# A change to a kernel

A Trainium2 kernel in raw Bass. Each change is traced through the code before it is run; then its result is given, and at the end why.

## The inputs

From the reference program:

~~~python
D_MODEL = 1024
BATCH = 1
SEQ = 512
DEPTH = 2
N_MIXERS = 3
GRID_W = 64
EPS = 1e-6
N_HEADS = 16
HEAD_DIM = D_MODEL // N_HEADS
N_KV_HEADS = 4
Q_BLOCK = 128
ROPE_THETA = 10000.0
HY_ORDER = 2
HY_EMB_DIM = 33
HY_FILTER_WIDTH = 64
HY_FAST_DECAY = 0.3
HY_SLOW_DECAY = 1.5
HY_TARGET = 1e-2
S5_GROUP = 16
S5_GROUPS = D_MODEL // S5_GROUP
S5_STATE = 64
S5_DT_MIN = 1e-3
S5_DT_MAX = 1e-1
D_FF = 2816
DEPTH_2 = 1
HEAD_DIM_2 = 64
N_HEADS_SWA = D_MODEL // (2 * HEAD_DIM_2)
N_KV_SWA = max(1, N_HEADS_SWA // 4)
N_HEADS_FOX = D_MODEL // (2 * HEAD_DIM_2)
WINDOW = 128
BLOCK = 128
D_FF_2 = ((8 * D_MODEL // 3 + 127) // 128) * 128
CONV_WIDTH = 3
NEG = -1e30
Q_A = N_HEADS_SWA * HEAD_DIM_2
KV_A = N_KV_SWA * HEAD_DIM_2
Q_B = N_HEADS_FOX * HEAD_DIM_2
F_B = N_HEADS_FOX
D_IN = Q_A + 2 * KV_A + 3 * Q_B + F_B
D_MIX = Q_A + Q_B
_drawn_inputs = setup_inputs
def setup_inputs(seed=0):
    out = dict(first_inputs(seed))
    for name, value in second_inputs(seed + 1).items():
        if name != "x":
            out[name + "_2"] = value
    return out
def setup_inputs(seed=0):
    import zlib
    import numpy as np
    out = dict(_drawn_inputs(seed))
    spreads = {}
    factors = {'norm1_g': 4.119,
     'norm2_g': 6.176,
     'final_g': 2.676,
     'attn_q_gain': 8.0,
     'attn_k_gain': 8.0,
     'hy_conv_b': 4.703,
     'hy_f_b1': 4.968,
     'hy_f_b2': 3.024,
     'hy_f_freq': 8.0,
     'ffn_conv_b': 8.0,
     'g_attn_2': 6.253,
     'sinks_2': 198.89,
     'g_mlp_2': 3.548,
     'conv_b_2': 8.0}
    for name, (base, spread) in spreads.items():
        noise = np.random.default_rng([zlib.crc32(name.encode()), seed]).standard_normal(out[name].shape)
        drawn = base * np.exp(spread * noise) if base else spread * noise
        out[name] = __import__('jax').numpy.asarray(drawn.astype(out[name].dtype))
    for name, factor in factors.items():
        out[name] = (out[name] * factor).astype(out[name].dtype)
    return out
~~~

## The kernel

This version passes the check below. Parts that the changes do not touch are left out, as marked.

~~~python
import math
import concourse.bass as bass
import numpy as np
from concourse import mybir
from concourse.alu_op_type import AluOpType as ALU
F32 = mybir.dt.float32
F32R = mybir.dt.float32r
ACT = mybir.ActivationFunctionType
AX = mybir.AxisListType
P = 128
L = 512
D = 1024
KT = D // P
LT = L // P
# ... lines 15 to 28 left out
ORDERS = 2
EMB = 33
FW = 64
# ... lines 32 to 51 left out
VECTOR_ROWS = _at
PT_TILES = -(-VECTOR_ROWS // P)
# ... lines 54 to 98 left out
def build_program(nc, A, C, out):
    CONST0 = 16512
    X0 = CONST0 + 8192
    HH0 = X0 + KT * L * 4
    HL0 = HH0 + KT * L * 4
    UNIT = 2 * KT * P
    RAW0 = HL0 + KT * L * 4
    HI0 = RAW0 + 2 * UNIT * 4
    LO0 = HI0 + 2 * UNIT * 4
    AREA = LO0 + 2 * UNIT * 4
# ... lines 109 to 111 left out
    def at(name, offset, shape, dt=F32):
        return nc.alloc_sbuf_tensor_at(name, shape, dt, offset=offset)
    def sizeof(shape):
        return 4 * int(np.prod(shape[1:]))
    def region(start, *wanted):
        made = []
        for name, shape, dt in wanted:
            made.append(at(name, start, shape, dt))
            start += (sizeof(shape) + 31) // 32 * 32
            assert start <= TOP, name
        return made
    (ident, ones, eps_col, vec, mod, gsc, silu_c, head_mean, swap_m, gain_cols, fcols, rms_cols, rstd_cols,
     mxs, nmx, sums, recs, es, bf_col, sink_b, nrm_cols) = region(
        CONST0,
        ("ident", [P, P], F32), ("ones_col", [P, 2], F32), ("eps_col", [P, 1], F32),
        ("vec", [P, VECTOR_ROWS], F32), ("mod", [P, 3, 6 * KT], F32), ("gsc", [P, 3, 2, KT], F32),
        ("silu_c", [P, 2, KT], F32), ("head_mean", [P, 2], F32), ("swap_m", [P, P], F32),
        ("gain_cols", [P, 2], F32), ("fcols", [FW, 3], F32), ("rms_cols", [P, 2, 8], F32),
# ... lines 130 to 132 left out
    x = at("x_res", X0, [P, KT, L])
    hh = at("h_hi", HH0, [P, KT, L], F32R)
    hl = at("h_lo", HL0, [P, KT, L], F32R)
    raw = [at(f"w_raw{i}", RAW0 + i * UNIT * 4, [P, UNIT]) for i in range(2)]
    whi = [at(f"w_hi{i}", HI0 + i * UNIT * 4, [P, UNIT], F32R) for i in range(2)]
    wlo = [at(f"w_lo{i}", LO0 + i * UNIT * 4, [P, UNIT], F32R) for i in range(2)]
    ada_raw = [at(f"ada_raw{i}", ADA0 + i * TRIPLE * 4, [P, TRIPLE]) for i in range(2)]
# ... lines 140 to 154 stand in the diff
        ("dif_h", [P, LT, 512], F32R), ("dif_l", [P, LT, 512], F32R))
    assert AREA + 65536 <= ADA0
    arg, turns = region(AREA + 32768, ("sin_arg", [FW, L], F32), ("sin_turns", [FW, L], F32))
    x_rows = at("x_rows", HH0, [P, LT, D])
    NORM0 = AREA + 57344
    nsq, nt1, nacc = region(NORM0, ("norm_sq", [P, 2, 512], F32), ("norm_t", [P, 2, 512], F32),
                            ("norm_sum", [P, 512], F32))
    assert NORM0 + 10240 <= ADA0
    qh, kh, vh, rope, qsq, qf, qt = region(
        AREA, ("q_heads", [HD, HEADS, L], F32), ("k_heads", [HD, KV_HEADS, L], F32),
        ("v_rows", [P, LT, KV_HEADS * HD], F32), ("rope_sb", [P, 2, L], F32),
        ("q_sq", [P, 2, 512], F32), ("q_f", [P, 2, 512], F32), ("q_t", [P, 2, 512], F32))
    rx, = region(AREA + 61440, ("head_factors", [P, 2, 512], F32))
    assert AREA + 65536 <= ADA0
    probs1, = region(AREA + 45056, ("probs1", [P, 2, 512], F32))
    probsT1, = region(AREA + 49152, ("probsT1", [P, 2, LT, 512], F32))
    hid_h, hid_l, fc, fs, fh = region(
        AREA, ("hid_h", [P, FH, L], F32R), ("hid_l", [P, FH, L], F32R), ("conv_g", [P, 2, L], F32),
        ("silu_g", [P, 2, L], F32), ("hid_f", [P, 2, L], F32))
    fv, = region(AREA + 69632, ("conv_v", [P, 2, L], F32))
# ... lines 175 to 198 left out
    raw_done, hi_done, used = sem("raw_done"), sem("hi_done"), sem("units_used")
    ada_in = [sem("ada_in0"), sem("ada_in1")]
    ada_st, ada_mm, ada_ev = sem("ada_steps"), sem("ada_columns"), sem("ada_mods")
    prep = sems("prep", "small vecs consts x trans cols silu")
    sn = sems("sin", "pe chain act")
    fl = sems("filt", "in fb fbused fa as_ pm nmm nrec nbt nrow phi plo mhi mlo sp ev st")
    xs = sems("xload", "in pe ev")
    def load(sp, r, it, parts):
        if r >= 2:
            sp.wait_ge(raw_done, r - 1 + 2 * it)
        for dst, src in parts(raw[r % 2]):
            sp.dma_start(dst, src).then_inc(raw_in[r % 2], 16)
    def split_hi(act, r, s, it, n):
        act.wait_ge(raw_in[r % 2], 32 * (r // 2 + 1) + 32 * it)
        if s >= 2:
            act.wait_ge(used, s - 1 + 2 * it)
        nc.scalar.activation(whi[s % 2][:, :n], raw[r % 2][:, :n], ACT.Copy).then_inc(hi_done, 1)
    def split_lo(dve, r, s, it, n):
        dve.wait_ge(hi_done, s + 1 + 2 * it)
        nc.vector.tensor_tensor(wlo[s % 2][:, :n], raw[r % 2][:, :n], whi[s % 2][:, :n].bitcast(F32),
                                ALU.subtract).then_inc(raw_done, 1)
    def three_pass(out_ap, lhs, rhs, first, last, check=True):
# ... lines 221 to 234 left out
    def split_ahead(eng, split, n_units, r0, s0, n_el, nxt, body, take=2):
# ... lines 236 to 243 left out
    ring = {}
# ... lines 245 to 252 left out
        ring[name] = (r_at, s_at, n_el, units)
# ... lines 254 to 256 left out
        src = w.rearrange("(k p) n -> p k n", p=P)
# ... lines 258 to 266 left out
        src = w[half * FH * P:(half + 1) * FH * P, :].rearrange("(k p) n -> p k n", p=P)
# ... lines 268 to 305 left out
    def ada_step(dve, T, c, it):
        dve.wait_ge(ada_in[c % 2], 16 * (4 * T + c // 2 + 1) + 16 * it)
        dve.wait_ge(ada_st, 9 * T + 1 + c + 2 * it)
        which = T // 4
        s = silu_c[:, which, c:c + 1] if isinstance(it, int) else silu_c[:, which, bass.ds(c + 2 * it, 1)]
        nc.vector.scalar_tensor_tensor(ada_acc[:], ada_raw[c % 2][:], s, ada_acc[:], ALU.mult, ALU.add)\
          .then_inc(ada_st, 1)
    def ada_columns(pe, T):
        pe.wait_ge(ada_st, 9 * T + 9)
        for i in range(3 * KT):
            last = nc.tensor.matmul(bank[6][:, i:i + 1], ada_acc[:, i * P:(i + 1) * P], ones[:, 0:1], start=True, stop=True)
        last.then_inc(ada_mm, 1)
    def ada_mods(dve, T):
# ... lines 319 to 324 left out
        nc.vector.tensor_tensor(m, bank[6][:, 0:3 * KT], vec[:, bias:bias + 3 * KT], ALU.add).then_inc(ada_ev, 1)
        dve.wait_ge(ada_ev, 2 * T + 1)
        nc.vector.scalar_tensor_tensor(gsc[:, b, h, :], m[:, KT:2 * KT], 1.0, vec[:, gain:gain + KT],
                                       ALU.add, ALU.mult).then_inc(ada_ev, 1)
    vec_pieces = []
    for name, n in VECTORS:
# ... lines 331 to 335 left out
        while done < n:
            g = COL[name] + done
            take = min(n - done, P - g % P)
            vec_pieces.append((vec_raw[g % P:g % P + take, g // P, :], rows[done:done + take, :]))
# ... lines 340 to 343 left out
    SMALL = [(ident[:], C["identity"]), (head_mean[:], C["head_mean"]), (swap_m[:], C["swap"]),
# ... lines 345 to 348 left out
    FIRST = [(zt[:], C["pos_t"]), (fw1[:], A["hy_f_w1"][0]), (fw2[:], A["hy_f_w2"][0]),
             (fcols[:, 0:1], column("hy_f_b1")), (fcols[:, 1:2], column("hy_f_b2")), (fcols[:, 2:3], column("hy_f_freq"))]
    FILT = [(fw3[:], A["hy_f_w3"][0]), (decay[:], C["decay"].rearrange("(t p) d -> p t d", p=P))]
    def table_parts(table, part):
        src = C[table][part].rearrange("(t p) k -> p t k", p=P)
        def parts(slot):
            v = slot[:].rearrange("p (t k) -> p t k", t=LT)
# ... lines 356 to 384 stand in the diff
        nc.scalar.activation(silu_c[:].rearrange("p a k -> p (a k)"), vec[:, COL["c"]:COL["c"] + 2 * KT], ACT.Silu)\
          .then_inc(prep["silu"], 1)
    def sin_pe(pe):
        pe.wait_ge(prep["small"], 16 * len(FIRST))
        nc.tensor.matmul(bank[0][0:FW, :], fw1[:], zt[:], start=True, stop=True).then_inc(sn["pe"], 1)
        pe.wait_ge(sn["act"], 1)
        nc.tensor.matmul(bank[1][0:FW, :], fw2[:], a1[:], start=True, stop=True).then_inc(sn["pe"], 1)
    def sin_dve(dve):
        n = 0
        for i in range(2):
            dve.wait_ge(sn["pe"], i + 1)
            for step in range(6):
                if n:
                    dve.wait_ge(sn["chain"], n)
                if step == 0:
                    if i:
                        dve.wait_ge(sn["act"], i)
                    ins = nc.vector.tensor_scalar(arg[:], bank[i][0:FW, :], fcols[:, i:i + 1], fcols[:, 2:3], ALU.add, ALU.mult)
# ... lines 403 to 414 left out
    def sin_act(act):
        for i, dst in enumerate((a1, a2)):
            act.wait_ge(sn["chain"], 6 * (i + 1))
            nc.scalar.activation(dst[:], arg[:], ACT.Sin).then_inc(sn["act"], 1)
    fl_st = [sem("filt_stored0"), sem("filt_stored1")]
    GROUPS = 2 * ORDERS
    tab_done = sem("tk_tables")
    def tables_act(act, name, hi):
        r0 = ring[name][0]
        for part in range(2):
            act.wait_ge(raw_in[(r0 + part) % 2], 32 * ((r0 + part) // 2 + 1))
            nc.scalar.activation(hi[:, part], raw[(r0 + part) % 2][:].rearrange("p (t k) -> p t k", t=LT), ACT.Copy)\
              .then_inc(tab_done, 1)
    def tables_dve(dve, name, hi, lo, before):
        r0 = ring[name][0]
        for part in range(2):
            dve.wait_ge(tab_done, before + part + 1)
            nc.vector.tensor_tensor(lo[:, part], raw[(r0 + part) % 2][:].rearrange("p (t k) -> p t k", t=LT),
                                    hi[:, part].bitcast(F32), ALU.subtract).then_inc(raw_done, 1)
    def filt_mm(pe, n):
# ... lines 435 to 441 left out
        ins.then_inc(fl["fb"], 1)
    def norm_mm(pe, n):
        pe.wait_ge(fl["fa"], n + 1)
        if n >= LT and n % LT == 0:
            pe.wait_ge(fl["nrec"], 2 * (n // LT))
        for b in range(4):
            ins = nc.tensor.matmul(bank[7][:, b:b + 1], asum[:, n % 2, b * P:(b + 1) * P], ones[:, 0:1],
                                   start=(n % LT == 0 and b == 0), stop=(n % LT == LT - 1), skip_group_check=True)
        ins.then_inc(fl["nmm"], 1)
    def norm_row_mm(pe, g):
# ... lines 452 to 454 left out
        for b in range(4):
            ins = nc.tensor.transpose(bank[6][:, b * P:(b + 1) * P], nrm_cols[:, b:b + 1].broadcast_to([P, P]), ident[:])
        ins.then_inc(fl["nbt"], 1)
    def spectra_mm(pe, g, part, k):
        e = 8 * g + 4 * part + k
        if e >= 2:
            pe.wait_ge(fl["ev"], e - 1)
        src = ((sum_h, sum_l), (dif_h, dif_l))[part]
        for t in range(LT):
            if k == 0:
                pe.wait_ge(fl["mlo" if part else "plo"], LT * g + t + 1)
            ks = slice(k * P, (k + 1) * P)
            ins = three_pass(bank[4 + e % 2][:], (tk_h[:, part, t, ks], tk_l[:, part, t, ks]),
                             (src[0][:, t], src[1][:, t]), t == 0, t == LT - 1)
        ins.then_inc(fl["sp"], 1)
    def filter_pe(pe):
        pe.wait_ge(sn["act"], 2)
# ... lines 472 to 487 stand in the diff
        chain = [0]
        step = sem("filt_zero_row")
        def fb(n):
            g, t = divmod(n, LT)
            dve.wait_ge(fl["fb"], n + 1)
            if n >= 2:
                dve.wait_ge(fl["pm"], n - 1)
                dve.wait_ge(fl["as_"], n - 1)
            dec = decay[:, t, (g % 2) * 512:(g % 2) * 512 + 512]
            nc.vector.tensor_tensor(fwd[:, n % 2], bank[2 * (n % 2)][:], dec, ALU.mult)
            ins = nc.vector.tensor_tensor(bwd[:, n % 2], bank[2 * (n % 2) + 1][:], dec, ALU.mult)
            if t == 0:
                ins.then_inc(step, 1)
                chain[0] += 1
                dve.wait_ge(step, chain[0])
                ins = nc.vector.memset(bwd[0:1, n % 2, :], 0.0)
            ins.then_inc(fl["fbused"], 1)
        def asum_(n):
            dve.wait_ge(fl["as_"], n + 1)
            if n >= 2:
                dve.wait_ge(fl["nmm"], n - 1)
            nc.vector.tensor_tensor(asum[:, n % 2], afwd[:], abwd[:], ALU.add).then_inc(fl["fa"], 1)
        def lo(n, part):
            dve.wait_ge(fl["mhi" if part else "phi"], n + 1)
            src, h, l_ = ((sum_f, sum_h, sum_l), (dif_f, dif_h, dif_l))[part]
            nc.vector.tensor_tensor(l_[:, n % LT], src[:, n % LT], h[:, n % LT].bitcast(F32), ALU.subtract)\
              .then_inc(fl["mlo" if part else "plo"], 1)
# ... lines 515 to 519 left out
        def ev(g, part, k):
            e = 8 * g + 4 * part + k
            dve.wait_ge(fl["sp"], e + 1)
            dve.wait_ge(fl["nrow"], g + 1)
            if e >= 2:
                dve.wait_ge(fl_st[e % 2], 16 * (e // 2))
            nc.vector.tensor_tensor(spec_out[:, e % 2], bank[4 + e % 2][:], rn_row[:], ALU.mult).then_inc(fl["ev"], 1)
        dve.wait_ge(fl["in"], 32)
        for n in range(LT):
# ... lines 529 to 538 stand in the diff
            m = LT * (g + 1)
            more = g + 1 < GROUPS
# ... lines 541 to 572 stand in the diff
            if n:
                act.wait_ge(fl["fa"], n)
            nc.scalar.activation(afwd[:], fwd[:, n % 2], ACT.Abs)
            nc.scalar.activation(abwd[:], bwd[:, n % 2], ACT.Abs).then_inc(fl["as_"], 1)
        def hi(n, part):
            act.wait_ge(fl["pm"], n + 1)
            if n >= LT:
# ... lines 580 to 589 stand in the diff
            act.wait_ge(fl["nbt"], g + 1)
            if g:
                act.wait_ge(fl["ev"], 8 * g)
            nc.scalar.activation(rn_row[:], bank[6][:], ACT.Copy).then_inc(fl["nrow"], 1)
            if g + 1 < GROUPS:
                for t in range(LT):
# ... lines 596 to 598 left out
    def filter_pool(pool):
        for n in range(GROUPS * LT):
# ... lines 601 to 605 left out
            nc.gpsimd.tensor_tensor(sum_f[:, t], fwd[:, n % 2], bwd[:, n % 2], ALU.add)
            nc.gpsimd.tensor_tensor(dif_f[:, t], fwd[:, n % 2], bwd[:, n % 2], ALU.subtract).then_inc(fl["pm"], 1)
# ... lines 608 to 610 left out
    def filter_sp(sp):
        for e in range(8 * GROUPS):
            g, part, k = e // 8, e // 4 % 2, e % 4
            o, dh = divmod(g, 2)
            sp.wait_ge(fl["ev"], e + 1)
            sp.dma_start(spectra[o, 2 * dh:2 * dh + 2, :, k, part, :].rearrange("q p c -> p q c"),
                         spec_out[:, e % 2].rearrange("p (q c) -> p q c", q=2)).then_inc(fl_st[e % 2], 16)
    def xload_sp(sp):
        sp.wait_ge(fl["fbused"], GROUPS * LT)
        sp.dma_start(x_rows[:], A["x"][0].rearrange("(t p) d -> p t d", p=P)).then_inc(xs["in"], 16)
    def xload_pe(pe):
        pe.wait_ge(xs["in"], 16)
        for k in range(KT):
            if k >= 4:
                pe.wait_ge(xs["ev"], k - 3)
# ... lines 626 to 637 stand in the diff
    class Norm:
        def __init__(self, ready, scale, shift, mods, nxt=None):
            self.s = norm_sems
            self.late = (ring[nxt][0] + 1, ring[nxt][1] + 1, ring[nxt][2]) if nxt else None
            self.ready, self.scale, self.shift, self.mods = ready, scale, shift, mods
            self.a, self.b, self.m = KT * norm_count["norms"], norm_count["norms"], KT * norm_count["modulated"]
# ... lines 644 to 656 stand in the diff
              .then_inc(s["rt"], 1)
            if self.late:
                r, su, n_el = self.late
                split_hi(act, r, su, 0, n_el)
            if self.shift is not None:
# ... lines 662 to 676 stand in the diff
                nc.gpsimd.tensor_tensor(wlo[su % 2][:, :n_el], raw[r % 2][:, :n_el], whi[su % 2][:, :n_el].bitcast(F32),
                                        ALU.subtract).then_inc(raw_done, 1)
        def pe(self, pe):
            s = self.s
            pe.wait_ge(s["ac"], ADDS * (self.b + 1))
            for t, src in enumerate((nacc, nsq[:, 0], nsq[:, 1])):
                if t:
                    pe.wait_ge(s["sq"], self.a + KT - 2 + t)
                for b in range(LT):
                    ins = nc.tensor.matmul(bank[7][:, b:b + 1], src[:, b * P:(b + 1) * P], ones[:, 0:1],
                                           start=(t == 0 and b == 0), stop=(t == 2), skip_group_check=True)
            ins.then_inc(s["st"], 1)
            pe.wait_ge(s["rc"], self.b + 1)
            for b in range(LT):
                ins = nc.tensor.transpose(bank[6][:, b * P:(b + 1) * P], rstd_cols[:, 0, b:b + 1].broadcast_to([P, P]), ident[:])
            ins.then_inc(s["bc"], 1)
        def dve(self, dve):
# ... lines 694 to 699 left out
            dve.wait_ge(self.ready[0], self.ready[1] + KT)
            for t in range(KT + 1):
# ... lines 702 to 711 left out
                if t >= 1:
                    dve.wait_ge(s["hi"], self.m + t)
                    nc.vector.scalar_tensor_tensor(hl[:, t - 1], nt1[:, (t - 1) % 2], self.shift(t - 1),
                                                   hh[:, t - 1].bitcast(F32), ALU.add, ALU.subtract).then_inc(s["lo"], 1)
            if self.late:
                dve.wait_ge(raw_done, self.late[0] + 1)
    def mod_norm(ready, b, h, nxt=None):
        return Norm(ready, lambda t: gsc[:, b, h, t:t + 1],
                    lambda t: mod[:, b, h * 3 * KT + t:h * 3 * KT + t + 1], 2 * (2 * b + h) + 2, nxt)
# ... lines 721 to 725 left out
    rp_in, qk = sem("rope_in"), sems("qk", "h0 qf st sw t rt rc rx bc done vd rot")
    NQK = 2 * 5
    qkv_r, qkv_s = ring["qkv"][0], ring["qkv"][1]
# ... lines 729 to 739 left out
    def project_pair(pe, s, dsts, ready):
        w = slot_w(s)
        for k in range(KT):
            pe.wait_ge(ready[0], ready[1] + k + 1)
# ... lines 744 to 757 left out
    def qkv_pe(pe, norm):
        def stat(T):
# ... lines 760 to 765 left out
            ins.then_inc(qk["st"], 1)
# ... lines 767 to 775 left out
rx[:, T % 2, b * P:(b + 1) * P], ident[:])
            ins.then_inc(qk["bc"], 1)
        for i in range(6):
            pe.wait_ge(raw_done, qkv_r + i + 1)
            if i < 5:
                for h in range(2):
# ... lines 782 to 788 left out
                    elif T > 1:
                        project(qkv_s + i, h, bank[T % 4][:]).then_inc(used if h else qk["h0"], 1)
# ... lines 791 to 812 left out
    def qkv_act(act, splits):
        def tile_in(T):
            if T % 2:
                act.wait_ge(used, qkv_s + T // 2 + 1)
            else:
                act.wait_ge(qk["h0"], T // 2 + 1)
            if T >= 2:
                act.wait_ge(qk["st"], T - 1)
# ... lines 821 to 824 left out
        def root(T):
            act.wait_ge(qk["st"], T + 1)
# ... lines 827 to 836 left out
        act.wait_ge(used, qkv_s + 6)
# ... lines 838 to 840 left out
    def qkv_dve(dve, splits):
# ... lines 842 to 848 left out
        def rotate(T):
# ... lines 850 to 855 left out
            nc.vector.tensor_tensor(qt[:, T % 2], qt[:, T % 2], qf[:, T % 2], ALU.add).then_inc(qk["rot"], 1)
# ... lines 857 to 877 left out
    class Attend:
# ... lines 879 to 885 left out
        def last(self, t):
# ... lines 887 to 933 left out
        def act(self, act, extra=None):
            s, steps = self.s, self.steps
            def move(i):
                h, t = steps[i]
                act.wait_ge(s["tr"], self.i0 + i + 1)
                if h >= 2:
                    act.wait_ge(s["o"], self.h0 + h - 1)
                n = self.width(t) // P
                nc.scalar.activation(self.probsT[:, h % 2, 0:n, t * P:(t + 1) * P],
                                     bank[3 + i % 2][:, 0:n * P].rearrange("p (k q) -> p k q", k=n), ACT.Copy).then_inc(s["pt"], 1)
            def heads_out(j):
                act.wait_ge(s["o"], self.h0 + 2 * j + 2)
                nc.scalar.activation(hh[:, self.tile0 + j], bank[5][:], ACT.Copy).then_inc(s["oh"], 1)
            for i, (h, t) in enumerate(steps):
                act.wait_ge(s["nm"], self.i0 + i + 1)
                if i >= 2:
                    act.wait_ge(s["tr"], self.i0 + i - 1)
                w = self.width(t)
                if self.kind == "alibi":
                    nc.scalar.activation(es[:, i % 4:i % 4 + 1], sink_b[:, h:h + 1], ACT.Exp, bias=nmx[:, i % 4:i % 4 + 1])
                    src, sc = biased[:, i % 2, 0:w], 1.0
                else:
                    src, sc = bank[i % 3][:, 0:w], SCALE
                nc.scalar.activation(self.probs[:, i % 2, 0:w], src, ACT.Exp, bias=nmx[:, i % 4:i % 4 + 1], scale=sc,
                                     accum_out=sums[:, i % 4:i % 4 + 1]).then_inc(s["ex"], 1)
                if i >= 1:
                    move(i - 1)
                if i % LT == 2 and i // LT >= 2 and i // LT % 2 == 0:
                    heads_out(i // LT // 2 - 1)
            move(len(steps) - 1)
            heads_out(self.heads // 2 - 1)
# ... lines 965 to 1022 left out
    class Back:
# ... lines 1024 to 1030 left out
        def pe(self, pe):
            for i in range(4):
                pe.wait_ge(raw_done, self.r0 + i + 1)
# ... lines 1034 to 1045 left out
        def dve(self, dve, split):
            for i in range(4):
                for h in range(2):
# ... lines 1049 to 1053 left out
                    nc.vector.scalar_tensor_tensor(x[:, m], bank[m % 4][:], gate(self.b, 0, m, 0, 0), x[:, m],
                                                   ALU.mult, ALU.add).then_inc(self.s["x"], 1)
        def act(self, act, split):
            for i in range(4):
                split(i)
    class Ffn:
        def __init__(self, b, w_up, w_down, norm, conv_w, conv_b, gate_off, both, nxt, T):
            self.s = sems(f"ffn{b}", "t0 a1 cv cg sl hd hi hl dn xd")
# ... lines 1062 to 1076 left out
        def pe(self, pe):
            s = self.s
            for half in (0, 1):
                r0, s0 = self.up[half][0:2]
                def up(c, it, half=half, r0=r0, s0=s0, gated=False):
                    U = FH * half + c
                    pe.wait_ge(raw_done, r0 + c + 1 + 2 * it)
# ... lines 1084 to 1104 left out
                def down(c, it, half=half, r0=r0, s0=s0):
                    V = KT * half + c
                    pe.wait_ge(raw_done, r0 + c + 1 + 2 * it)
# ... lines 1108 to 1119 left out
        def act(self, act):
            s = self.s
            for half in (0, 1):
                r0, s0, n_el, n = self.up[half]
                def up(c, it, half=half, s0=s0):
                    U = FH * half + c
                    p = U % 2
                    act.wait_ge(s["t0"], U + 1 + 2 * it)
                    g = self.cols(half, c, it, "g")
                    mid = g[2] if self.both else g[1]
                    nc.scalar.activation(fc[:, p], bank[2 * p][:], ACT.Identity, bias=g[3], scale=mid).then_inc(s["a1"], 1)
                    act.wait_ge(used, s0 + c + 1 + 2 * it)
                    if self.both:
                        v = self.cols(half, c, it, "v")
                        nc.scalar.activation(fv[:, p], bank[2 * p + 1][:], ACT.Identity, bias=v[3], scale=v[2]).then_inc(s["a1"], 1)
                    act.wait_ge(s["cg"], U + 1 + 2 * it)
                    nc.scalar.activation(fs[:, p], fc[:, p], ACT.Silu).then_inc(s["sl"], 1)
                    act.wait_ge(s["hd"], U + 1 + 2 * it)
                    nc.scalar.activation(tile_of(hid_h, c, it, 2), fh[:, p], ACT.Copy).then_inc(s["hi"], 1)
                act.preload_act_table(ACT.Silu)
                split_ahead(act, split_hi, n, r0, s0, n_el, self.dn[half][0:3], up)
                nxt = self.up[1][0:3] if half == 0 else self.nxt
                r0, s0, n_el, n = self.dn[half]
                split_ahead(act, split_hi, n, r0, s0, n_el, nxt, lambda c, it: None, 2 - half)
        def cols(self, half, c, it, which):
# ... lines 1145 to 1149 left out
        def dve(self, dve):
            s = self.s
            for half in (0, 1):
                r0, s0, n_el, n = self.up[half]
                def up(c, it, half=half):
# ... lines 1155 to 1157 left out
                    if not self.both:
                        dve.wait_ge(s["a1"], U + 1 + 2 * it)
                        nc.vector.scalar_tensor_tensor(fc[:, p, 1:L], bank[2 * p][:, 0:L - 1], g[0], fc[:, p, 1:L],
                                                       ALU.mult, ALU.add).then_inc(s["cv"], 1)
                        dve.wait_ge(s["cv"], U + 1 + 2 * it)
                        nc.vector.scalar_tensor_tensor(fc[:, p, 0:L - 1], bank[2 * p][:, 1:L], g[2], fc[:, p, 0:L - 1],
                                                       ALU.mult, ALU.add).then_inc(s["cg"], 1)
                        val = bank[2 * p + 1][:]
                    else:
                        v = self.cols(half, c, it, "v")
                        dve.wait_ge(s["a1"], 2 * U + 1 + 4 * it)
                        nc.vector.scalar_tensor_tensor(fc[:, p, 1:L], bank[2 * p][:, 0:L - 1], g[1], fc[:, p, 1:L],
                                                       ALU.mult, ALU.add).then_inc(s["cv"], 1)
                        dve.wait_ge(s["cv"], 3 * U + 1 + 6 * it)
                        nc.vector.scalar_tensor_tensor(fc[:, p, 2:L], bank[2 * p][:, 0:L - 2], g[0], fc[:, p, 2:L],
                                                       ALU.mult, ALU.add).then_inc(s["cg"], 1)
                        dve.wait_ge(s["a1"], 2 * U + 2 + 4 * it)
                        nc.vector.scalar_tensor_tensor(fv[:, p, 1:L], bank[2 * p + 1][:, 0:L - 1], v[1], fv[:, p, 1:L],
                                                       ALU.mult, ALU.add).then_inc(s["cv"], 1)
                        dve.wait_ge(s["cv"], 3 * U + 2 + 6 * it)
                        nc.vector.scalar_tensor_tensor(fv[:, p, 2:L], bank[2 * p + 1][:, 0:L - 2], v[0], fv[:, p, 2:L],
                                                       ALU.mult, ALU.add).then_inc(s["cv"], 1)
# ... lines 1180 to 1187 left out
                nxt = self.up[1][0:3] if half == 0 else self.nxt
# ... lines 1189 to 1193 left out
                def down(c, it, half=half, s0=s0):
# ... lines 1195 to 1197 left out
                    nc.vector.scalar_tensor_tensor(xt, bank[4 + V % 2][:], gate(self.b, 1, c, it, 2), xt,
                                                   ALU.mult, ALU.add).then_inc(s["xd"], 1)
# ... lines 1200 to 1207 left out
    def hyena_sp(sp):
        over(sp, IN_UNITS, lambda c, it: load(sp, in_r + c, it, cols2(A["hy_w_in"][0], 2 * P * c, 4 * P, it)))
        for part in range(2):
            load(sp, ring["td"][0] + part, 0, table_parts("dft_signal", part))
        for i in range(2):
            sp.wait_ge(fl_st[i], 16 * 4 * GROUPS)
# ... lines 1214 to 1216 left out
    def hyena_in_pe(pe, norm):
        def unit(c, it, gated=False):
            pe.wait_ge(raw_done, in_r + c + 1 + 2 * it)
# ... lines 1220 to 1246 left out
    def hyena_in_dve(dve):
        def unit(c, it):
            for h in range(2):
                dve.wait_ge(hs["m"], 2 * c + h + 1 + 4 * it)
                t1 = u_tile(c, it, h, slice(1, L))
                nc.vector.scalar_tensor_tensor(t1, bank[2 * (c % 2) + h][:, 0:L - 1], dcol("hy_conv_w", 2 * c + h, it, 4), t1,
                                               ALU.mult, ALU.add).then_inc(hs["d1"], 1)
            for h in range(2):
                dve.wait_ge(hs["d1"], 2 * c + h + 1 + 4 * it)
                t0 = u_tile(c, it, h, slice(0, L - 1))
                nc.vector.scalar_tensor_tensor(t0, bank[2 * (c % 2) + h][:, 1:L], dcol("hy_conv_w", 6 * KT + 2 * c + h, it, 4), t0,
                                               ALU.mult, ALU.add).then_inc(hs["d2"], 1)
# ... lines 1259 to 1306 left out
    def hyena_pe(pe):
        for n in range(KT):
            turn_pe(pe, n)
        pe.wait_ge(raw_done, ring["td"][0] + 2)
# ... lines 1311 to 1318 left out
    def hyena_dve(dve):
# ... lines 1320 to 1326 left out
        def product(g):
# ... lines 1328 to 1330 left out
            for k in range(LT):
# ... lines 1332 to 1344 left out
                if k == LT - 1:
                    ins.then_inc(raw_done, 1)
                nc.vector.tensor_tensor(y_f[:, 1], pt1[:, 1], pt2[:, 0], ALU.add).then_inc(hs["yf"], 1)
# ... lines 1348 to 1398 left out
    hy = sems("hybrid", "in hp ea ed ft fc fb ch fa aux wfh stored ones")
# ... lines 1400 to 1402 left out
    def hybrid_sp(sp):
# ... lines 1404 to 1411 left out
        sp.wait_ge(hy["fb"], 1)
        for i, src in enumerate((f_8, f_m8)):
# ... lines 1414 to 1416 left out
        for i, dst in enumerate((qfx[HD:HD + 1], kfx[HD + 1:HD + 2])):
            sp.dma_start(dst, gates[i].unsqueeze(0)).then_inc(hy["aux"], 16)
    def hybrid_pool(pool):
        pool.wait_ge(n6.done[0], n6.done[1] + KT)
        pool.wait_ge(raw_done, win_r + 2)
# ... lines 1422 to 1439 left out
    def hybrid_pe(pe, norm):
        for i in range(9):
            pe.wait_ge(raw_done, win_r + i + 1)
# ... lines 1443 to 1482 left out
    def tile_ready(eng, T):
        if T % 2:
            eng.wait_ge(used, win_s + T // 2 + 1)
        else:
            eng.wait_ge(hy["hp"], T // 2 + 1)
# ... lines 1488 to 1508 left out
    def hybrid_dve(dve, splits):
# ... lines 1510 to 1516 left out
        for T in range(18):
# ... lines 1518 to 1531 left out
            if T == 10:
# ... lines 1533 to 1539 left out
                nc.vector.tensor_scalar(f_m8[:], f_n[:], -1.0 / SCALE, None, ALU.mult).then_inc(hy["fb"], 1)
    fo = sems("out", "pe ev")
    fo_dma = sem("out_stored")
    def out_pe(pe, norm):
        pe.wait_ge(norm.done[0], norm.done[1] + KT)
        for i in range(2 * LT):
            t, half = divmod(i, 2)
            if i >= 4:
                pe.wait_ge(fo["ev"], i - 3)
            for k in range(4):
                ins = nc.tensor.transpose(bank[i % 4][:, k * P:(k + 1) * P], x[:, 4 * half + k, t * P:(t + 1) * P], ident[:])
            ins.then_inc(fo["pe"], 1)
    def out_act(act):
        for i in range(2 * LT):
            t, half = divmod(i, 2)
            act.wait_ge(fo["pe"], i + 1)
            nc.scalar.activation(out_rows[:, t, half * 512:half * 512 + 512], bank[i % 4][:], ACT.Copy).then_inc(fo["ev"], 1)
    def out_sp(sp):
        for t in range(LT):
            sp.wait_ge(fo["ev"], 2 * t + 2)
            sp.dma_start(out[0, t * P:(t + 1) * P, :], out_rows[:, t]).then_inc(fo_dma, 16)
        sp.wait_ge(fo_dma, 16 * LT)
    back1 = Back("wo", "wo", A["attn_w_o"][0], 0, (hh, hl), lambda k: [(attn1.s["ol"], attn1.j0 + k + 1)])
# ... lines 1563 to 1569 stand in the diff
    n4 = mod_norm((back2.s["x"], 0), 1, 1, "up1_0")
    ffn1 = Ffn(1, A["ffn_w_up"][1], A["ffn_w_down"][1], n4, "ffn_conv_w", "ffn_conv_b", 0, False, ring["win"][0:3], 4)
    n5 = Norm((ffn1.s["xd"], KT), lambda t: col("final_g", t), None, None)
    n6 = mod_norm(n5.done, 2, 0, "win")
    n7 = mod_norm((back3.s["x"], 0), 2, 1, "up2_0")
    ffn2 = Ffn(2, A["w_up_2"], A["w_down_2"], n7, "conv_w_2", "conv_b_2", FF, True, None, None)
    n8 = Norm((ffn2.s["xd"], KT), lambda t: col("g_final_2", t), None, None)
    def ahead(split, eng, key, nxt):
        r0, s0, n_el, n = ring[key]
        def go(i):
            if i + 2 < n:
                split(eng, r0 + i + 2, s0 + i + 2, 0, n_el)
            elif nxt and not (i + 1 == n and nxt.startswith("up")):
                r, s, m, _ = ring[nxt]
                split(eng, r + i + 2 - n, s + i + 2 - n, 0, m)
        return go
    with nc.Block() as block:
        @block.sync
        def _(sp):
            prep_sp(sp)
            for i in range(2):
                load(sp, qkv_r + i, 0, cols2(A["attn_w_qkv"][0], 2 * P * i, 0, 0))
            filter_sp(sp)
            xload_sp(sp)
            sp.wait_ge(fl["ev"], 8 * GROUPS)
            sp.dma_start(rope[:], C["rope"].rearrange("s p l -> p s l")).then_inc(rp_in, 16)
            for i in range(2, 6):
                load(sp, qkv_r + i, 0, cols2(A["attn_w_qkv"][0], 2 * P * i, 0, 0))
# ... lines 1598 to 1602 left out
            hybrid_sp(sp)
            back3.sp(sp)
            ffn2.sp(sp)
            out_sp(sp)
        @block.gpsimd
        def _(pool):
# ... lines 1609 to 1615 stand in the diff
            for T in (2, 3):
                ada_load_first(pool, T)
                ada_load_rest(pool, T)
            n3.pool(pool)
            n4.pool(pool)
            pool.wait_ge(used, out_s + 4)
            for T in (4, 5):
                ada_load_first(pool, T)
                ada_load_rest(pool, T)
            n5.pool(pool)
            n6.pool(pool)
            hybrid_pool(pool)
            n7.pool(pool)
            n8.pool(pool)
# ... lines 1630 to 1645 stand in the diff
            n2.act(act)
            ffn0.act(act)
            n3.act(act)
            hyena_in_act(act)
            hyena_act(act)
            back2.act(act, ahead(split_hi, act, "hyout", "up1_0"))
# ... lines 1652 to 1655 left out
            hybrid_act(act, ahead(split_hi, act, "win", "wout"))
            swa.act(act)
            fox.act(act)
            back3.act(act, ahead(split_hi, act, "wout", "up2_0"))
            n7.act(act)
            ffn2.act(act)
            n8.act(act)
# ... lines 1663 to 1675 stand in the diff
            attn1.dve(dve, lambda i: ada_step(dve, 1, i // 8, 0) if i % 8 == 5 else None)
            ada_mods(dve, 1)
            back1.dve(dve, ahead(split_lo, dve, "wo", "up0_0"))
            n2.dve(dve)
            ffn0.dve(dve)
            n3.dve(dve)
            ada_step(dve, 3, KT - 1, 0)
            hyena_in_dve(dve)
            hyena_dve(dve)
            back2.dve(dve, ahead(split_lo, dve, "hyout", "up1_0"))
# ... lines 1686 to 1689 left out
            ada_step(dve, 5, KT - 1, 0)
            hybrid_dve(dve, ahead(split_lo, dve, "win", "wout"))
            swa.dve(dve)
            fox.dve(dve)
            back3.dve(dve, ahead(split_lo, dve, "wout", "up2_0"))
            n7.dve(dve)
            ffn2.dve(dve)
# ... lines 1697 to 1704 stand in the diff
            xload_pe(pe)
            n1.pe(pe)
            qkv_pe(pe, n1)
            attn1.pe(pe, [(qk["done"], NQK), (qk["vd"], 1)])
            ada_columns(pe, 1)
            back1.pe(pe)
# ... lines 1711 to 1734 left out
def kernel(**inputs):
# ... lines 1736 to 1739 left out
    for name in USED_INPUTS:
        a = np.ascontiguousarray(inputs[name])
        arrays[f"in_{name}"] = a
        A[name] = nc.dram_tensor(f"in_{name}", a.shape, mybir.dt.from_np(a.dtype), kind="ExternalInput").ap()
    for name, a in shape_constants().items():
        a = np.ascontiguousarray(a)
        arrays[f"table_{name}"] = a
        C[name] = nc.dram_tensor(f"table_{name}", a.shape, mybir.dt.from_np(a.dtype), kind="ExternalInput").ap()
# ... lines 1748 to 1751 left out
~~~

## The check

Each version is built for the chip and then run in the instruction-level simulator with its race detector on. The run must end, and the outputs must be finite and agree with the reference within bounds. A version can fail by a data race, a semaphore race, a deadlock, NaN or inf, wrong values, a read of memory that it has not written, or a refusal by the build. The simulator fills memory that was never written with NaN and refuses most reads of bytes that still belong to an earlier tile.

## Change 1, to the kernel above

~~~diff
--- before.py
+++ after.py
@@ -140,15 +140,16 @@
     ada_acc = at("ada_acc", ADA0 + 2 * TRIPLE * 4, [P, TRIPLE])
     bank = [nc.alloc_psum_tensor(f"bank{i}", [P, 512], F32) for i in range(8)]
     spectra = nc.dram_tensor("spectra", (ORDERS, NCH, P, LT, 2, CH), F32).ap()
-    vec_raw = at("vec_raw", X0, [P, PT_TILES, P])
     sum_f, dif_f = region(X0, ("sum_f", [P, LT, 512], F32), ("dif_f", [P, LT, 512], F32))
     decay = at("decay_sb", HH0, [P, LT, D])
     fw3 = at("fw3", HL0, [FW, 4 * D])
-    fwd, bwd, afwd, abwd, asum, spec_out, rn_row, zt, a1, a2, fw1, fw2 = region(
+    fwd, bwd, afwd, abwd, asum, spec_out, rn_row, zt, a1, a2, fw1, fw2, vec_raw = region(
         HI0, ("fwd", [P, 2, 512], F32), ("bwd", [P, 2, 512], F32), ("afwd", [P, 512], F32),
         ("abwd", [P, 512], F32), ("asum", [P, 2, 512], F32), ("spec_out", [P, 2, 512], F32),
         ("rn_row", [P, 512], F32), ("pos_sb", [EMB, L], F32), ("a1", [FW, L], F32),
-        ("a2", [FW, L], F32), ("fw1", [EMB, FW], F32), ("fw2", [FW, FW], F32))
+        ("a2", [FW, L], F32), ("fw1", [EMB, FW], F32), ("fw2", [FW, FW], F32),
+        ("vec_raw", [P, PT_TILES, P], F32))
+    assert HI0 + 29184 + sizeof([P, PT_TILES, P]) <= AREA
     tk_h, tk_l, sum_h, sum_l, dif_h, dif_l = region(
         AREA, ("tk_h", [P, 2, LT, 512], F32R), ("tk_l", [P, 2, LT, 512], F32R),
         ("sum_h", [P, LT, 512], F32R), ("sum_l", [P, LT, 512], F32R),
@@ -356,29 +357,30 @@
             return [(v[:, t:t + 2, :], src[:, t:t + 2, :]) for t in (0, 2)]
         return parts
     def prep_sp(sp):
+        for dst, src in FILT:
+            sp.dma_start(dst, src).then_inc(fl["in"], 16)
+        for part in range(2):
+            load(sp, ring["tk"][0] + part, 0, table_parts("dft_kernel", part))
         for dst, src in vec_pieces:
             sp.dma_start(dst, src).then_inc(prep["vecs"], 16)
-        for part in range(2):
-            load(sp, ring["tk"][0] + part, 0, table_parts("dft_kernel", part))
-        for dst, src in FILT:
-            sp.dma_start(dst, src).then_inc(fl["in"], 16)
     def prep_act(act):
         for dst, src in FIRST:
             act.dma_start(dst, src).then_inc(prep["small"], 16)
         for dst, src in SMALL:
             act.dma_start(dst, src).then_inc(prep["consts"], 16)
-    def prep_dve(dve):
+    def ones_dve(dve):
         nc.vector.memset(ones[:], 1.0)
         nc.vector.memset(eps_col[:], EPS).then_inc(prep["cols"], 1)
+    def prep_dve(dve):
         dve.wait_ge(prep["trans"], 1)
-        nc.vector.tensor_copy(vec[:, 0:4 * P], bank[6][:, 0:4 * P])
-        nc.vector.tensor_copy(vec[:, 4 * P:VECTOR_ROWS], bank[7][:, 0:VECTOR_ROWS - 4 * P]).then_inc(prep["cols"], 1)
+        nc.vector.tensor_copy(vec[:, 0:4 * P], bank[4][:, 0:4 * P])
+        nc.vector.tensor_copy(vec[:, 4 * P:VECTOR_ROWS], bank[5][:, 0:VECTOR_ROWS - 4 * P]).then_inc(prep["cols"], 1)
     def prep_pe(pe):
         pe.wait_ge(prep["vecs"], 16 * len(vec_pieces))
         pe.wait_ge(prep["consts"], 16 * len(SMALL))
         for t in range(PT_TILES):
             n = min(P, VECTOR_ROWS - t * P)
-            last = nc.tensor.transpose(bank[6 + t // 4][:, (t % 4) * P:(t % 4) * P + n], vec_raw[0:n, t, :], ident[0:n, 0:n])
+            last = nc.tensor.transpose(bank[4 + t // 4][:, (t % 4) * P:(t % 4) * P + n], vec_raw[0:n, t, :], ident[0:n, 0:n])
         last.then_inc(prep["trans"], 1)
     def silu_act(act):
         act.wait_ge(prep["cols"], 2)
@@ -472,16 +474,19 @@
         pe.wait_ge(fl["in"], 32)
         for n in range(LT):
             filt_mm(pe, n)
-        pe.wait_ge(raw_done, 2)
         for g in range(GROUPS):
             for t in range(LT):
                 norm_mm(pe, LT * g + t)
+            if g == 0:
+                prep_pe(pe)
+                pe.wait_ge(raw_done, 2)
+                pe.wait_ge(prep["cols"], 2)
             for part in range(2):
                 for k in range(LT):
                     spectra_mm(pe, g, part, k)
                     if part == 0 and k == 0:
                         norm_row_mm(pe, g)
-                    nxt = {(0, 1): 0, (0, 2): 1, (1, 0): 2, (1, 1): 3}.get((part, k))
+                    nxt = {(0, 0): 0, (0, 1): 1, (0, 3): 2, (1, 0): 3}.get((part, k))
                     if nxt is not None and g + 1 < GROUPS:
                         filt_mm(pe, LT * (g + 1) + nxt)
     def filter_dve(dve):
@@ -529,10 +534,12 @@
             fb(n)
             if n:
                 asum_(n - 1)
+        tables_dve(dve, "tk", tk_h, tk_l, 0)
         asum_(LT - 1)
         for n in range(LT):
             lo(n, 0)
         rec(0)
+        prep_dve(dve)
         dve.wait_ge(prep["silu"], 1)
         ada_zero(dve, 0)
         for g in range(GROUPS):
@@ -541,32 +548,32 @@
             for t in range(LT):
                 lo(LT * g + t, 1)
             ev(g, 0, 0)
-            ev(g, 0, 1)
             if more:
                 fb(m)
-            ev(g, 0, 2)
+            ev(g, 0, 1)
             if more:
                 fb(m + 1)
                 asum_(m)
+            ev(g, 0, 2)
+            ada_step(dve, 0, 2 * g, 0)
             ev(g, 0, 3)
             if more:
                 asum_(m + 1)
-            ada_step(dve, 0, 2 * g, 0)
+                fb(m + 2)
             ev(g, 1, 0)
-            if more:
-                fb(m + 2)
-            ev(g, 1, 1)
             if more:
                 fb(m + 3)
                 asum_(m + 2)
+            ev(g, 1, 1)
+            if more:
                 asum_(m + 3)
                 for t in range(LT):
                     lo(m + t, 0)
-            ada_step(dve, 0, 2 * g + 1, 0)
             ev(g, 1, 2)
-            ev(g, 1, 3)
             if more:
                 rec(g + 1)
+            ada_step(dve, 0, 2 * g + 1, 0)
+            ev(g, 1, 3)
     def filter_act(act):
         def abs_(n):
             act.wait_ge(fl["fbused"], n + 1)
@@ -580,10 +587,12 @@
                 act.wait_ge(fl["sp"], 8 * (n // LT - 1) + 4 * (part + 1))
             src, h = ((sum_f, sum_h), (dif_f, dif_h))[part]
             nc.scalar.activation(h[:, n % LT], src[:, n % LT], ACT.Copy).then_inc(fl["mhi" if part else "phi"], 1)
+        tables_act(act, "tk", tk_h)
         for n in range(LT):
             abs_(n)
         for n in range(LT):
             hi(n, 0)
+        silu_act(act)
         for g in range(GROUPS):
             for t in range(LT):
                 hi(LT * g + t, 1)
@@ -626,12 +635,17 @@
             for t in range(LT):
                 ins = nc.tensor.transpose(bank[k % 4][:, t * P:(t + 1) * P], x_rows[:, t, k * P:(k + 1) * P], ident[:])
             ins.then_inc(xs["pe"], 1)
-    def xload_act(act):
+    def xload_act(act, norm):
         act.wait_ge(fl["plo"], GROUPS * LT)
         act.wait_ge(fl["mlo"], GROUPS * LT)
         for k in range(KT):
             act.wait_ge(xs["pe"], k + 1)
             nc.scalar.activation(x[:, k], bank[k % 4][:], ACT.Copy).then_inc(xs["ev"], 1)
+            norm.square(act, k)
+            if k == 3:
+                for i in range(2):
+                    act.wait_ge(fl_st[i], 16 * 4 * GROUPS)
+                split_hi(act, qkv_r, qkv_s, 0, UNIT)
     norm_sems = sems("norm", "sq ac st rt rc bc t1 hi lo")
     ADDS = KT - 3
     norm_count = {"norms": 0, "modulated": 0}
@@ -644,13 +658,17 @@
             norm_count["norms"] += 1
             norm_count["modulated"] += shift is not None
             self.done = (norm_sems["lo"], self.a)
+        def square(self, act, t):
+            act.wait_ge(self.ready[0], self.ready[1] + t + 1)
+            if t >= 2:
+                act.wait_ge(self.s["ac"], ADDS * self.b + max(t - 2, 1))
+            nc.scalar.activation(nsq[:, t % 2], x[:, t], ACT.Square).then_inc(self.s["sq"], 1)
         def act(self, act):
+            for t in range(KT):
+                self.square(act, t)
+            self.factors_act(act)
+        def factors_act(self, act):
             s = self.s
-            for t in range(KT):
-                act.wait_ge(self.ready[0], self.ready[1] + t + 1)
-                if t >= 2:
-                    act.wait_ge(s["ac"], ADDS * self.b + max(t - 2, 1))
-                nc.scalar.activation(nsq[:, t % 2], x[:, t], ACT.Square).then_inc(s["sq"], 1)
             act.preload_act_table(ACT.Sqrt)
             act.wait_ge(s["st"], self.b + 1)
             nc.scalar.activation(rms_cols[:, 0, 0:LT], bank[7][:, 0:LT], ACT.Sqrt, bias=eps_col[:], scale=1.0 / D)\
@@ -662,15 +680,19 @@
                 for t in range(KT):
                     act.wait_ge(s["t1"], self.m + t + 1)
                     nc.scalar.activation(hh[:, t], nt1[:, t % 2], ACT.Identity, bias=self.shift(t)).then_inc(s["hi"], 1)
-        def pool(self, pool):
+        def add_squares(self, eng, ops):
             s = self.s
             if self.b:
-                pool.wait_ge(s["st"], self.b)
+                eng.wait_ge(s["st"], self.b)
             for t in range(1, KT - 2):
-                pool.wait_ge(s["sq"], self.a + t + 1)
+                eng.wait_ge(s["sq"], self.a + t + 1)
                 if t >= 2:
-                    pool.wait_ge(s["ac"], ADDS * self.b + t - 1)
-                nc.gpsimd.tensor_tensor(nacc[:], nsq[:, 0] if t == 1 else nacc[:], nsq[:, t % 2], ALU.add).then_inc(s["ac"], 1)
+                    eng.wait_ge(s["ac"], ADDS * self.b + t - 1)
+                ops.tensor_tensor(nacc[:], nsq[:, 0] if t == 1 else nacc[:], nsq[:, t % 2], ALU.add).then_inc(s["ac"], 1)
+        def pool(self, pool):
+            self.add_squares(pool, nc.gpsimd)
+            self.split_late(pool)
+        def split_late(self, pool):
             if self.late:
                 r, su, n_el = self.late
                 pool.wait_ge(hi_done, su + 1)
@@ -1563,7 +1585,7 @@
     back2 = Back("hyout", "hyout", A["hy_w_out"][0], 1, (z_h, z_l), lambda k: [(hs["zl2"], k + 1)])
     back3 = Back("wout", "wout", A["w_out_2"], 2, (hh, hl),
                  lambda k: [(swa.s["ol"], swa.j0 + k + 1)] if k < 4 else [(fox.s["ol"], fox.j0 + k - 3)])
-    n1 = mod_norm((xs["ev"], 0), 0, 0)
+    n1 = mod_norm((xs["ev"], 0), 0, 0, "qkv")
     n2 = mod_norm((back1.s["x"], 0), 0, 1, "up0_0")
     ffn0 = Ffn(0, A["ffn_w_up"][0], A["ffn_w_down"][0], n2, "ffn_conv_w", "ffn_conv_b", 0, False, ring["hyin"][0:3], 2)
     n3 = mod_norm((ffn0.s["xd"], KT), 1, 0, "hyin")
@@ -1609,7 +1631,7 @@
             ada_load_first(pool, 0)
             filter_pool(pool)
             ada_load_first(pool, 1)
-            n1.pool(pool)
+            n1.split_late(pool)
             qkv_pool(pool)
             ada_load_rest(pool, 1)
             n2.pool(pool)
@@ -1630,16 +1652,10 @@
         @block.scalar
         def _(act):
             prep_act(act)
-            silu_act(act)
             sin_act(act)
-            tables_act(act, "tk", tk_h)
             filter_act(act)
-            for i in range(2):
-                act.wait_ge(fl_st[i], 16 * 4 * GROUPS)
-            split_hi(act, qkv_r, qkv_s, 0, UNIT)
-            split_hi(act, qkv_r + 1, qkv_s + 1, 0, UNIT)
-            xload_act(act)
-            n1.act(act)
+            xload_act(act, n1)
+            n1.factors_act(act)
             qkv_act(act, ahead(split_hi, act, "qkv", "wo"))
             attn1.act(act)
             back1.act(act, ahead(split_hi, act, "wo", "up0_0"))
@@ -1663,13 +1679,12 @@
             out_act(act)
         @block.vector
         def _(dve):
-            prep_dve(dve)
+            ones_dve(dve)
             sin_dve(dve)
-            tables_dve(dve, "tk", tk_h, tk_l, 0)
             filter_dve(dve)
             ada_mods(dve, 0)
+            n1.add_squares(dve, nc.vector)
             split_lo(dve, qkv_r, qkv_s, 0, UNIT)
-            split_lo(dve, qkv_r + 1, qkv_s + 1, 0, UNIT)
             n1.dve(dve)
             qkv_dve(dve, ahead(split_lo, dve, "qkv", "wo"))
             ada_zero(dve, 1)
@@ -1697,8 +1712,6 @@
             n8.dve(dve)
         @block.tensor
         def _(pe):
-            prep_pe(pe)
-            pe.wait_ge(prep["cols"], 2)
             sin_pe(pe)
             filter_pe(pe)
             ada_columns(pe, 0)
~~~

### Trace

1. Hunks in order.
   - `vec_raw` moves from X0 to the end of the HI0 region, with an assert.
   - `prep_sp` issues FILT, then tables, then `vec_pieces`. `ones_dve` is split from `prep_dve`. The vector transposes move from banks 6/7 to 4/5.
   - `filter_pe`: `prep_pe`, `raw_done` 2 and `cols` 2 go inside group 0, and `filt_mm` moves earlier.
   - `filter_dve`: `tables_dve` and `prep_dve` move in, and the ev/fb/asum/rec order changes.
   - `filter_act`: `tables_act` and `silu_act` move in.
   - `xload_act` interleaves squares and one `split_hi`.
   - `Norm` is cut into `square`, `factors_act`, `add_squares` and `split_late`.
   - `n1` gains late unit "qkv". Pool runs only `n1.split_late`; DVE runs `n1.add_squares`, then one `split_lo`.

2. Space of `vec_raw`. Before it: four 4096-byte tensors, six of 2048 and two of 256, giving 16384+12288+512 = 29184, the assert's constant. HI0 to AREA is 4·2048·4 = 32768, leaving 3584, or 7 tiles of 512. `VECTORS` is left out, so PT_TILES is not printed; nothing printed shows more than 7. Its bytes lie in `wlo[1]` (HI0+24576 up). That slot's first split comes after xload, long after `prep_pe` reads. Closed.

3. Does `norm_mm` read `ones` too early, now that the PE's opening `cols` wait is gone? It waits `fl["fa"]`, which `asum_` raises after `ones_dve` on the same DVE queue, a strict FIFO by the Trainium skill. `ident` is read first in `prep_pe`, behind `consts`. Closed.

4. Do banks 4/5 clash? The transposes write them; DVE copies out and raises `cols` to 2. PE waits `cols` 2 before `spectra_mm` 0 writes bank 4. Closed by that wait.

5. Startup cycle? DVE: fb(0), fb(1), asum_(0), fb(2) (needs `as_` 1), asum_(1), fb(3), asum_(2), `tables_dve`. Act runs `tables_act` before `abs_(0)`, needing only raw loads. Then asum_(3), lo, `rec(0)` (needs `nmm` 4, which PE issues before `prep_pe`), `prep_dve` (needs `trans`). Act reaches `silu_act` after hi(0..3,0), which need only `pm`. No cycle.

6. Steady cycle? Group 0, m=4. PE after spectra e=0 issues filt 4; DVE does ev(0), fb(4). After e=1 filt 5; DVE ev(1), fb(5), asum_(4). filt 6 follows e=3, which needs `ev` 2; DVE reaches fb(6) after ev(3). filt 7 follows e=4, needing `ev` 3; fb(7) follows ev(4). `rec(1)` now precedes ev(7): it needs `norm_mm` of group 1, which PE reaches after e=7; that needs only `ev` 6, raised by ev index 5. No cycle; the last group skips these branches. Some lines of `filt_mm` and `rec` are left out.

7. Interleaved load and squares. `nsq` occupies AREA+57344 onward, over `dif_l`. `square(0)` follows `xs["pe"]` 1, which PE raises after all spectra matmuls; these complete in program order. Square 2 waits `ac` 1, for which DVE needs `sq` 2. Square 7 waits `ac` 5, and the fifth add needs `sq` 6. `ada_mods(0)` on DVE needs PE's columns, issued before `xload_pe`. No stall. The add is legal on VectorE in SBUF.

8. First qkv unit. Act at k=3 waits both `fl_st`, then `split_hi` writes `whi[0]`, over `fwd`/`bwd`, both consumed by then. DVE's `split_lo` writes `wlo[0]`, over `spec_out`, whose stores are covered through `hi_done`. Closed for data.

9. Second qkv unit: are the two increments of `raw_done` ordered? Previously both qkv units were DVE `split_lo` calls, in queue order. Now unit qkv_r is incremented by DVE and unit qkv_r+1 by Pool, in `split_late`:
   `pool.wait_ge(hi_done, su + 1)` then `nc.gpsimd.tensor_tensor(wlo[su % 2]...).then_inc(raw_done, 1)`.
   Pool's wait means `hi_done` = qkv_s+2, raised by act's late `split_hi` in `factors_act`, which comes after `act.wait_ge(s["st"], 1)`. `st` comes from PE, after `ac` 5 and `sq` 8. `ac` 5 is raised by DVE's fifth add, *before* `split_lo(dve, qkv_r, ...)` in DVE's queue. So nothing in Pool's chain requires that `split_lo` to be finished, or even started.

10. Does another wait close it? Act's `split_hi` also waits `raw_in` of the second load, and `used` only for s >= 2, which is an earlier PE consumption. Pool's preceding work is `ada_load_first(pool, 1)` and filter adds, with no route printed from the qkv `split_lo`. DVE's final `dve.wait_ge(raw_done, self.late[0] + 1)` waits qkv_r+2, ordering DVE's later increments only. In the other norms the first unit's `split_lo` sits in the preceding DVE stage, before that stage's last ready increment; act needs all those increments before `st`, so it is covered there. `n1` is without that cover: its ready increments, `xs["ev"]`, are raised by act, and `add_squares` stands on DVE ahead of `split_lo`.

11. Who waits at the ambiguous value? `load` for qkv_r+2 does `sp.wait_ge(raw_done, r - 1)` = qkv_r+1, before overwriting the raw slot DVE reads; `qkv_pe` waits `raw_done` qkv_r+1 before unit 0. Base qkv_r plus one increment satisfies both, whether it comes from DVE or Pool. If Pool's came first, the slot still being split would be overwritten and `wlo[0]` read stale.

12. On likely timing DVE's single subtract lands well before PE statistics, the root, the late copy and Pool's subtract, so values would probably be right. The missing order exists on every schedule, though, and a detector following waits sees two unordered increments able to meet one wait. No earlier certain fault appeared among the moved buffers, banks or cycles. The forecast is a semaphore race on `raw_done` between DVE's first qkv split and Pool's second.

Verdict before the run: it fails with a semaphore race (chance of passing: 13 in 100).

### Result

The version deadlocked.

~~~text
DeadlockException: Deadlock detected!
simulate(): machine quiescent with 32 timeline(s) still parked — deadlock:
  core 0 I-1382: parked on SemWait { wait: SyncWait { sync_type: semaphore, id: 123, ant_name: Some("filt_fa"), wait_mode: sem_ge_imm, wait_value: Some(7), wait_reg: None }, receive_overhead_ns: 8 }
  core 0 I-206: parked on SemWait { wait: SyncWait { sync_type: semaphore, id: 135, ant_name: Some("filt_ev"), wait_mode: sem_ge_imm, wait_value: Some(6), wait_reg: None }, receive_overhead_ns: 0 }
  core 0 I-4127: parked on SemWait { wait: SyncWait { sync_type: semaphore, id: 126, ant_name: Some("filt_nmm"), wait_mode: sem_ge_imm, wait_value: Some(5), wait_reg: None }, receive_overhead_ns: 7 }
  core 0 I-8476: parked on SemWait { wait: SyncWait { sync_type: semaphore, id: 135, ant_name: Some("filt_ev"), wait_mode: sem_ge_imm, wait_value: Some(6), wait_reg: None }, receive_overhead_ns: 29 }
[cut]
~~~

## Trying a fix

The message, cut after four waits, shows `filt_nmm` at 5, `filt_ev` at 6 and `filt_fa` at 7. In group 0, `asum_(m + 2)` is `asum_(6)` on DVE and needs `nmm` 5, from `norm_mm(4)`. PE reaches that only after spectra e=7, which waits `ev` 6. The sixth `ev` is `ev(0, 1, 1)`, which the change placed behind `asum_(m + 2)`: a cycle, missed by step 6. `filt_fa` 7 fits `abs_(7)`. This repair raises `ev` 6 first, so the sum moves behind that `ev`; other sums need no later norm. Separately, step 9's finding stands: Pool's `raw_done` increment is unordered with DVE's. A Pool wait for `qkv_r + 1` orders it; putting `split_lo` before `add_squares` would block square 2.

~~~diff
--- before.py
+++ after.py
@@ -564,7 +564,7 @@
             if more:
                 fb(m + 3)
-                asum_(m + 2)
             ev(g, 1, 1)
             if more:
+                asum_(m + 2)
                 asum_(m + 3)
                 for t in range(LT):
@@ -1632,4 +1632,5 @@
             filter_pool(pool)
             ada_load_first(pool, 1)
+            pool.wait_ge(raw_done, qkv_r + 1)
             n1.split_late(pool)
             qkv_pool(pool)
~~~

With `ev` 6 raised, PE finishes e=7 and starts `norm_mm(4)`, whose `fa` 5 is already there; the sums then advance with it, and `rec(g + 1)` follows. Pool's added wait counts the two table units and DVE's first qkv split, none of which needs Pool's late split, so no cycle forms. The main risk is a wait in the left-out lines of `filt_mm`, `rec` or `filter_pool`, or another race that the deadlock hid. Passing is the likelier outcome. Chance of passing: 77 in 100.

The patched version passed the check.

The run confirms that the deadlock is gone and the check passes; the patched version was not run on a chip. Together the two hunks cure both faults, though neither was tested alone. They give up only the early `asum_(m + 2)` and Pool's freedom to split before DVE. "other sums need no later norm" is false: `asum_(7)` needs `nmm` 6, from group 1's `norm_mm(5)`; it is safe because `ev(g, 1, 1)` precedes it.

## Why change 1 failed

Each queue runs in order, so a wait is unsatisfiable when the awaited increment can come only after one that the waiting queue raises behind that wait. Before the change `ev(g, 1, 1)` stood ahead of `asum_(m + 2)`, which kept these lines safe. The Trainium skill's hang page lists unsatisfiable waits as a hang cause, and its PSUM page calls the VectorE queue strict FIFO, so a chip would be expected to hang too (not run).

For the second fault the rule is that of a wait for at least a count: an increment that it did not count is safe when ordered after the wait, or after the increments that it counted. Pool's `raw_done` increment was ordered after neither. Before the change both qkv splits were DVE calls, in queue order.

The trace in hindsight. Step 6 went wrong. It claimed "No cycle" after tracing `fb`, `filt_mm`, `rec(1)` and the `ev` counts, and it treated `ev` 6 as freely "raised by ev index 5". It never checked the `nmm` wait inside the next group's `asum_`. Step 5 did run `rec(0)` against `nmm`, so the same check was at hand.

Step 12's ranking falls with it, since "No earlier certain fault" was untrue. The finding of steps 9 to 11 follows from the printed queues, but no run showed it: the deadlock came first, and the patched version already carries `pool.wait_ge(raw_done, qkv_r + 1)`, which makes Pool wait for DVE's `split_lo`. Step 11 overstates one harm. `project_pair` waits for its `ready` semaphore. If the left-out call passes `n1.done`, that is the norm's `lo`, which DVE raises only after its `split_lo`, so PE would not read `wlo[0]` before that split. The hazard that remains is SP's load overwriting the raw slot that DVE has yet to read.

To carry over. When calls are reordered on one queue of a software pipeline, list every wait inside each moved call and find where the other queue issues the awaited increment. Here the `nmm` wait in `asum_` pointed past the `ev` that came after it.
